# A change to a kernel

A Trainium2 kernel in Tile. Each change is traced through the code before it is run; then its result is given, and at the end why.

## The inputs

From the reference program:

~~~python
D_MODEL = 1024
BATCH = 1
SEQ = 512
DEPTH = 2
HEAD_DIM = 64
A_HEADS = 4
B_HEADS = 6
C_Q_HEADS = 6
C_KV_HEADS = 2
C_GROUP = C_Q_HEADS // C_KV_HEADS
A_W = A_HEADS * HEAD_DIM
B_W = B_HEADS * HEAD_DIM
C_W = C_Q_HEADS * HEAD_DIM
C_KV_W = C_KV_HEADS * HEAD_DIM
Q_BLOCK = 128
BAND_BLOCK = 128
SWA_WINDOW = 128
DILATED_PATTERNS = ((128, 1), (512, 4), (2048, 16))
ROPE_THETA = 10000.0
RMS_EPS = 1e-6
SPLIT_SIZES = (A_W, A_W, A_W, A_HEADS, A_W,
               B_W, B_W, B_W, B_W,
               C_W, C_KV_W, C_KV_W, C_W,
               D_MODEL, D_MODEL, D_MODEL)
IN_COLS = sum(SPLIT_SIZES)
kernel_name = "hybrid_fox_dilated_swa_gated_block"
_drawn_inputs = setup_inputs
def setup_inputs(seed: int = 0) -> dict:
    key = jax.random.key(seed)
    ks = jax.random.split(key, 10)
    f32 = jnp.float32
    x = jax.random.normal(ks[0], (BATCH, SEQ, D_MODEL), f32)
    norm_g = 1.0 + 0.05 * jax.random.normal(ks[1], (DEPTH, D_MODEL), f32)
    w_in = jax.random.normal(ks[2], (DEPTH, D_MODEL, IN_COLS), f32) * D_MODEL ** -0.5
    b_forget = 2.5 + 0.5 * jax.random.normal(ks[3], (DEPTH, A_HEADS), f32)
    sinks = 0.5 * jax.random.normal(ks[4], (DEPTH, C_Q_HEADS), f32)
    w_br_a = jax.random.normal(ks[5], (DEPTH, A_W, D_MODEL), f32) * A_W ** -0.5
    w_br_b = jax.random.normal(ks[6], (DEPTH, B_W, D_MODEL), f32) * B_W ** -0.5
    w_br_c = jax.random.normal(ks[7], (DEPTH, C_W, D_MODEL), f32) * C_W ** -0.5
    w_out = jax.random.normal(ks[8], (DEPTH, D_MODEL, D_MODEL), f32) * D_MODEL ** -0.5
    final_norm_g = 1.0 + 0.05 * jax.random.normal(ks[9], (D_MODEL,), f32)
    return {"x": x, "norm_g": norm_g, "w_in": w_in, "b_forget": b_forget, "sinks": sinks,
            "w_br_a": w_br_a, "w_br_b": w_br_b, "w_br_c": w_br_c, "w_out": w_out,
            "final_norm_g": final_norm_g}
def setup_inputs(seed=0):
    import zlib
    import numpy as np
    out = dict(_drawn_inputs(seed))
    spreads = {}
    factors = {'norm_g': 2.834, 'sinks': 8.0}
    for name, (base, spread) in spreads.items():
        noise = np.random.default_rng([zlib.crc32(name.encode()), seed]).standard_normal(out[name].shape)
        drawn = base * np.exp(spread * noise) if base else spread * noise
        out[name] = __import__('jax').numpy.asarray(drawn.astype(out[name].dtype))
    for name, factor in factors.items():
        out[name] = (out[name] * factor).astype(out[name].dtype)
    return out
~~~

## The kernel

This version passes the check below.

~~~python
from contextlib import ExitStack
import concourse.bass as bass
import concourse.tile as tile
from concourse import mybir
from concourse._compat import with_exitstack
F32 = mybir.dt.float32
F32R = mybir.dt.float32r
I32 = mybir.dt.int32
AF = mybir.ActivationFunctionType
ALU = mybir.AluOpType
P = 128
S = 512
D = 1024
L = 2
KT = 8
HD = 64
EPS = 1e-6
BIG = 1e30
COL = dict(qa=0, ka=256, va=512, fa=768, za=772, qb=1028, kb=1412, vb=1796, zb=2180,
           qc=2564, kc=2948, vc=3076, zc=3204, ga=3588, gb=4612, gc=5636)
NBR = (2, 3, 3)
CH = 520
RING = 6
def _chunks():
    out = []
    for l in range(L):
        for k in range(KT):
            out.append((("v", l, k), 512))
        for j in range(4):
            out.append((("f", l, j), 520))
        cols = []
        for n, w in (("qa", 2), ("ka", 2), ("za", 2), ("qb", 3), ("kb", 3), ("zb", 3),
                     ("qc", 3), ("kc", 1), ("zc", 3), ("ga", 8), ("gb", 8), ("gc", 8)):
            cols += [COL[n] + P * i for i in range(w)]
        for c in cols:
            for h in range(2):
                out.append((("u", l, c, h), 512))
        for br in range(3):
            for i in range(8):
                out.append((("p", l, br, i), P * NBR[br]))
        for e in range(8):
            for h in range(2):
                out.append((("o", l, e, h), 512))
    return out
def _offsets():
    off, at = {}, 0
    for key, n in _chunks():
        off[key] = (at, n)
        at += P * n
    return off, at
@with_exitstack
def tile_trunk(ctx: ExitStack, tc: tile.TileContext, xT, wpk, gT, gfT, bfg, snk,
               mask_a, mask_b, mask_c, ident_d, upper_d, cos_d, sin_d, out):
    nc = tc.nc
    off, _ = _offsets()
    sb = ctx.enter_context(tc.tile_pool(name="sb", bufs=1))
    pp = ctx.enter_context(tc.tile_pool(name="pp", bufs=1, space=bass.MemoryType.PSUM))
    ctx.enter_context(tc.manual_schedule())
    uid = [0]
    def T(shape, dt, tag, bufs=1):
        uid[0] += 1
        return sb.tile(shape, dt, tag=tag, name=f"{tag}_{uid[0]}", bufs=bufs)
    def PS(tag, bufs):
        uid[0] += 1
        return pp.tile([P, S], F32, tag=tag, name=f"{tag}_{uid[0]}", bufs=bufs)
    def mm_bank():
        return PS("mm", 3)
    def att_bank():
        return PS("att", 4)
    def pv_bank():
        return PS("pv", 1)
    def tmp():
        return T([P, S], F32, "tmp", 7)
    def rd(ap):
        return ap.bitcast(F32)
    def const(src, shape, tag):
        t = T(shape, F32, tag)
        nc.sync.dma_start(t, src)
        return t
    g_sb = T([P, L, KT], F32, "g")
    nc.scalar.dma_start(g_sb, gT)
    x1d = tc.dram_tile([P, KT, S], F32, name="x1d")
    ones = T([P, 1], F32, "ones")
    nc.vector.memset(ones, 1.0)
    items = []
    def step(pe, chunks=()):
        items.append((list(chunks), pe))
    def do(*fns):
        for fn in fns:
            if fn is not None:
                items.append((None, fn))
    def mm3(ps, wh, wl, xh, xl, first, last):
        nc.tensor.matmul(ps, wh, xh, start=first, stop=False)
        nc.tensor.matmul(ps, wh, xl, start=False, stop=False)
        nc.tensor.matmul(ps, wl, xh, start=False, stop=last)
    def unit(l, col):
        return [("u", l, col, h) for h in range(2)]
    def run_unit(HL, xh, xl):
        ps = mm_bank()
        for k in range(KT):
            wh, wl = HL[k // 4]
            c = (k % 4) * P
            mm3(ps, wh[:, c:c + P], wl[:, c:c + P], xh[k], xl[k], k == 0, k == KT - 1)
        return ps
    XH, XL = [None] * KT, [None] * KT
    st = {}
    def split_x(x, l, k, parts=1):
        XH[k] = T([P, S], F32R, f"xh{k}")
        XL[k] = T([P, S], F32R, f"xl{k}")
        g = g_sb[:, l, k:k + 1]
        w = S // parts
        for c in range(0, S, w):
            c = slice(c, c + w)
            nc.scalar.activation(XH[k][:, c], x[:, c], AF.Copy, scale=g)
        for c in range(0, S, w):
            c = slice(c, c + w)
            nc.vector.scalar_tensor_tensor(XL[k][:, c], x[:, c], g, rd(XH[k][:, c]),
                                           op0=ALU.mult, op1=ALU.subtract)
    def square_sum(x, k):
        if k == 0:
            st["acc"] = T([P, S], F32, "ys", 2)
            nc.scalar.activation(st["acc"], x, AF.Square)
        else:
            sq = tmp()
            nc.scalar.activation(sq, x, AF.Square)
            eng = nc.vector if k == KT - 1 else nc.gpsimd
            eng.tensor_tensor(st["acc"], st["acc"], sq, op=ALU.add)
    def rms_pe(_, tbs=range(4), acc="acc"):
        ps = st["ss"] = pv_bank()
        for n, tb in enumerate(tbs):
            nc.tensor.matmul(ps[:, tb:tb + 1], st[acc][:, n * P:(n + 1) * P], ones,
                             start=True, stop=True)
    def rms_post(tbs=range(4)):
        c = slice(tbs[0], tbs[-1] + 1)
        v, t, vh = (T([P, 4], F32, n)[:, c] for n in ("rv", "rt", "rh"))
        seed = T([P, 4], I32, "r0")[:, c]
        st["r"] = T([P, 4], F32, "r")
        r = st["r"][:, c]
        nc.vector.tensor_scalar(v, st["ss"][:, c], 1.0 / D, EPS, op0=ALU.mult, op1=ALU.add)
        nc.vector.tensor_scalar(seed, v.bitcast(I32), -0.5, float(0x5F3759DF), op0=ALU.mult, op1=ALU.add)
        nc.vector.tensor_scalar(vh, v, -0.5, None, op0=ALU.mult)
        y = seed.bitcast(F32)
        for _ in range(3):
            nc.vector.tensor_tensor(t, y, y, op=ALU.mult)
            nc.vector.tensor_tensor(t, t, vh, op=ALU.mult)
            nc.vector.scalar_tensor_tensor(r, t, 1.5, y, op0=ALU.add, op1=ALU.mult)
            y = r
    def rbc_pe(_, tbs=range(4)):
        ps = st["rb"] = pv_bank()
        for n, tb in enumerate(tbs):
            nc.tensor.transpose(ps[:, n * P:(n + 1) * P],
                                st["r"][:, tb:tb + 1].to_broadcast([P, P]), st["ident"])
    def rbc_post():
        rbc = st["rbc"] = T([P, S], F32, "rbc")
        nc.scalar.copy(rbc, st["rb"])
    def v_item(l, k):
        def pe(HL):
            if k == 0:
                st["vb"] = [att_bank() for _ in range(4)]
            wh, wl = HL[0]
            for tb in range(4):
                xh, xl = XH[k][:, tb * P:(tb + 1) * P], XL[k][:, tb * P:(tb + 1) * P]
                ps = st["vb"][tb]
                nc.tensor.matmul(ps, xh, wh[:, :S], start=k == 0, stop=False)
                nc.tensor.matmul(ps, xh, wl[:, :S], start=False, stop=False)
                nc.tensor.matmul(ps, xl, wh[:, :S], start=False, stop=k == KT - 1)
        step(pe, [("v", l, k)])
    def vbc_evac():
        st["VB"] = []
        for tb in range(4):
            t = T([P, 8, P], F32R, f"vb{tb}")
            ps = st["vb"][tb].rearrange("p (h d) -> p h d", h=8)
            r = st["r"][:, tb:tb + 1]
            nc.scalar.activation(t[:, :, :HD], ps, AF.Copy, scale=r)
            nc.vector.scalar_tensor_tensor(t[:, :, HD:], ps, r, rd(t[:, :, :HD]),
                                           op0=ALU.mult, op1=ALU.subtract)
            st["VB"].append(t)
    def va_item(l):
        W = 260
        def one(HL, tb, ps):
            n = 0
            for j in range(4):
                wh, wl = HL[j]
                for kk in range(2):
                    k = 2 * j + kk
                    xh, xl = XH[k][:, tb * P:(tb + 1) * P], XL[k][:, tb * P:(tb + 1) * P]
                    w = slice(kk * W, (kk + 1) * W)
                    nc.tensor.matmul(ps[:, :W], xh, wh[:, w], start=k == 0, stop=False)
                    nc.tensor.matmul(ps[:, :W], xh, wl[:, w], start=False, stop=False)
                    nc.tensor.matmul(ps[:, :W], xl, wh[:, w], start=False, stop=k == KT - 1)
        def pe(HL):
            st["va"] = []
            for tb in range(4):
                ps = att_bank() if tb == 3 else mm_bank()
                one(HL, tb, ps)
                st["va"].append(ps)
        def post():
            st["VA"] = []
            f = st["f"] = T([P, 4, 4], F32, "f")
            for tb in range(4):
                t = T([P, 4, P], F32R, f"va{tb}")
                ps = st["va"][tb]
                p3 = ps[:, :256].rearrange("p (h d) -> p h d", h=4)
                r = st["r"][:, tb:tb + 1]
                nc.vector.scalar_tensor_tensor(f[:, tb, :], ps[:, 256:260], r,
                                               st["bf"][:, 4 * l:4 * l + 4],
                                               op0=ALU.mult, op1=ALU.add)
                nc.scalar.activation(t[:, :, :HD], p3, AF.Copy, scale=r)
                nc.vector.scalar_tensor_tensor(t[:, :, HD:], p3, r, rd(t[:, :, :HD]),
                                               op0=ALU.mult, op1=ALU.subtract)
                st["VA"].append(t)
            e = T([P, 4, 4], F32, "fe")
            nc.scalar.activation(e, f, AF.Abs)
            nc.scalar.activation(e, e, AF.Exp, scale=-1.0)
            nc.scalar.activation(e, e, AF.Ln, bias=1.0)
            lf = st["lf"] = T([P, 4, 4], F32, "lf")
            nc.vector.scalar_tensor_tensor(lf, f, 0.0, e, op0=ALU.min, op1=ALU.subtract)
        return pe, post, [("f", l, j) for j in range(4)]
    def cum_pe(_):
        ps = st["cu"] = pv_bank()
        lf = st["lf"]
        o3 = ps[:, 0:16].rearrange("p (b h) -> p b h", b=4)
        nc.tensor.matmul(ps[:, 0:16], st["upper"], lf.rearrange("p b h -> p (b h)"),
                         start=True, stop=False)
        ob = ones.to_broadcast([P, P])
        for b in range(3):
            n = 3 - b
            nc.tensor.matmul(o3[:, b + 1:4, :], ob, lf[:, b:b + 1, :].to_broadcast([P, n, 4]),
                             start=False, stop=b == 2)
    def cum_post():
        c8 = T([P, 16], F32, "c8")
        ch = T([P, 16], F32R, "ch")
        cc = st["cc"] = T([P, 16, 2], F32, "cc")
        nc.vector.tensor_scalar(c8, st["cu"][:, 0:16], -8.0, None, op0=ALU.mult)
        nc.vector.tensor_copy(ch, c8)
        nc.vector.tensor_copy(cc[:, :, 0], rd(ch))
        nc.vector.tensor_tensor(cc[:, :, 1], c8, rd(ch), op=ALU.subtract)
    def crow_prep(p):
        cb = st["cb"] = T([P, 4, P], F32, "tmp", 7)
        cc = st["cc"].rearrange("p (b h) t -> p b h t", b=4)
        c4 = cb.rearrange("p b (w r) -> p b w r", w=4)
        for n, h in ((0, 2 * p + 1), (2, 2 * p)):
            nc.vector.tensor_copy(c4[:, :, n:n + 2, :],
                                  cc[:, :, h, :].unsqueeze(3).to_broadcast([P, 4, 2, 32]))
    def crow_item(p):
        def pe(_):
            ps = st["cr"] = mm_bank()
            for tb in range(4):
                nc.tensor.transpose(ps[:, tb * P:(tb + 1) * P], st["cb"][:, tb, :], st["ident"])
        def post():
            ps = st["cr"]
            nc.scalar.copy(st["K2", 2 * p][HD:, :], ps[HD:, :])
            nc.scalar.copy(st["K2", 2 * p + 1][:HD, :], ps[:HD, :])
        return pe, post
    def qk_tile():
        return T([P, S], F32R, "qk", 12)
    def plain(ps):
        t = tmp()
        nc.vector.tensor_tensor(t, ps, st["rbc"], op=ALU.mult)
        return t
    def rope_1(ps):
        t, sw = plain(ps), tmp()
        for a, b in ((0, 32), (32, 0), (64, 96), (96, 64)):
            nc.sync.dma_start(sw[a:a + 32, :], t[b:b + 32, :])
        return t, sw
    def rope_2(t, sw):
        nc.gpsimd.tensor_tensor(sw, sw, st["sin"], op=ALU.mult)
        nc.vector.tensor_tensor(t, t, st["cos"], op=ALU.mult)
        nc.vector.tensor_tensor(t, t, sw, op=ALU.add)
    def q_fill(t, h, aug):
        for o in range(2):
            a, b = slice(HD * o, HD * o + HD), slice(HD - HD * o, 2 * HD - HD * o)
            q = st["QS", h + o] = qk_tile()
            if aug:
                q2 = st["Q2", h + o] = qk_tile()
                nc.gpsimd.memset(rd(q2[b, :]), 1.0 / 32)
            nc.scalar.copy(q[a, :], t[a, :])
            nc.vector.tensor_tensor(q[b, :], t[a, :], rd(q[a, :]), op=ALU.subtract)
            if aug:
                nc.scalar.copy(q2[a, :], t[a, :])
    def k_fill(t, h, aug):
        for o in range(2):
            a, b = slice(HD * o, HD * o + HD), slice(HD - HD * o, 2 * HD - HD * o)
            kh = st["KH", h + o] = qk_tile()
            k2 = st["K2", h + o] = qk_tile()
            nc.scalar.copy(kh[a, :], t[a, :])
            nc.vector.tensor_tensor(k2[a, :], t[a, :], rd(kh[a, :]), op=ALU.subtract)
            nc.scalar.copy(kh[b, :], t[a, :])
            if not aug:
                nc.gpsimd.tensor_tensor(k2[b, :], t[a, :], rd(kh[a, :]), op=ALU.subtract)
    def qk_item(l, kind, n, h):
        rope = kind[1] != "a"
        fill = q_fill if kind[0] == "q" else k_fill
        d = {}
        def pe(HL):
            d["ps"] = run_unit(HL, XH, XL)
        def p1():
            if rope:
                d["t"], d["sw"] = rope_1(d["ps"])
            else:
                d["t"] = plain(d["ps"])
        def p2():
            fill(d["t"], h, True)
        def p3():
            rope_2(d["t"], d["sw"])
            fill(d["t"], h, False)
        return unit(l, COL[kind] + P * n), pe, p1, None if rope else p2, p3 if rope else None
    def z_item(l, kind, n, pair):
        d = {}
        def pe(HL):
            d["ps"] = run_unit(HL, XH, XL)
        def p1():
            zr = d["zr"] = tmp()
            nc.vector.scalar_tensor_tensor(zr, d["ps"], 0.25, st["rbc"], op0=ALU.mult, op1=ALU.mult)
            sz = st["sz", pair] = T([P, S], F32, "sz", 2)
            nc.scalar.activation(sz, zr, AF.Tanh, scale=2.0)
        def p2():
            sz = st["sz", pair]
            nc.vector.scalar_tensor_tensor(sz, sz, 1.0, d["zr"], op0=ALU.add, op1=ALU.mult)
        return unit(l, COL[kind] + P * n), pe, p1, p2, None
    NSB = (2, 2, 3, 4)
    def s_item(l, h):
        d = {}
        band = h >= 10
        def pe(_):
            q = st["QS", h]
            q2 = st["Q2", h] if h < 4 else q
            kv = h if not band else 100 + (h - 10) // 3
            kh, k2 = st["KH", kv], st["K2", kv]
            d["ps"] = []
            def blk(ps, i, a, n):
                qs = slice(i * P, (i + 1) * P)
                nc.tensor.matmul(ps, q[:, qs], kh[:, a:a + n], start=True, stop=False)
                nc.tensor.matmul(ps, q2[:, qs], k2[:, a:a + n], start=False, stop=True)
            if band:
                for b in range(2):
                    bank = att_bank()
                    for j in range(2):
                        i = 2 * b + j
                        blk(bank[:, j * 256:(j + 1) * 256], i, max(0, i - 1) * P, 256)
                    d["ps"] += [bank[:, 0:P] if b == 0 else bank[:, 0:256], bank[:, 256:512]]
            else:
                bank = att_bank()
                blk(bank[:, 0:256], 0, 0, 256)
                blk(bank[:, 256:512], 1, 0, 256)
                d["ps"] += [bank[:, 0:P], bank[:, 256:512]]
                for i, n in ((2, 384), (3, 512)):
                    bank = att_bank()
                    blk(bank[:, :n], i, 0, n)
                    d["ps"].append(bank[:, :n])
        def post():
            pt = st["P"] = T([P, 1280], F32, "P")
            ng = T([P, 4], F32, "ng", 2)
            den = T([P, 4], F32, "den", 2)
            at = 0
            blks = []
            for i in range(4):
                n = d["ps"][i].shape[-1]
                if band:
                    m = st["mc"][:, 256 - n:256]
                    init = st["nsnk"][:, l * 6 + h - 10:l * 6 + h - 9]
                else:
                    m = st["ma" if h < 4 else "mb"][:, 384 - P * i:512]
                    init = 3.0e38
                pb = pt[:, at:at + n]
                nc.vector.tensor_tensor_reduce(pb, d["ps"][i], m, -0.125, init, ALU.add, ALU.min,
                                               accum_out=ng[:, i:i + 1])
                nc.scalar.activation(pb, pb, AF.Exp, bias=ng[:, i:i + 1], scale=-1.0,
                                     accum_out=den[:, i:i + 1])
                blks.append(pb)
                at += n
            es = None
            if band:
                es = T([P, 4], F32, "es", 2)
                nc.scalar.activation(es, ng, AF.Exp, bias=st["snk"][:, l * 6 + h - 10:l * 6 + h - 9])
            d["x"] = (den, es, blks)
        def scale():
            den, es, blks = d["x"]
            if True:
                if band:
                    nc.vector.tensor_tensor(den, den, es, op=ALU.add)
                nc.vector.reciprocal(den, den)
                for i in range(4):
                    nc.vector.tensor_scalar(blks[i], blks[i], den[:, i:i + 1], None, op0=ALU.mult)
        return pe, post, scale
    def t_item(h):
        d = {}
        band = h >= 10
        def pe(_):
            pt = st["P"]
            def tr(ps, c, src):
                nc.tensor.transpose(ps[:, c * P:(c + 1) * P], pt[:, src * P:(src + 1) * P], st["ident"])
            if band:
                b0, b1 = att_bank(), att_bank()
                diag = lambda i: 0 if i == 0 else 2 * i
                prev = lambda i: 2 * i - 1
                for c, s in enumerate((diag(3), diag(1), prev(2))):
                    tr(b0, c, s)
                for c, s in enumerate((diag(2), prev(3), diag(0), prev(1))):
                    tr(b1, c, s)
                d["bk"] = [(b0, 384, 128), (b1, 512, 512)]
            else:
                at = (0, 1, 3, 6)
                b0, b1, b2 = att_bank(), att_bank(), att_bank()
                for i in range(4):
                    tr(b0, i, at[i])
                tr(b1, 0, at[3] + 3)
                for i in range(1, 4):
                    tr(b1, i, at[i] + 1)
                for i in range(2, 4):
                    tr(b2, i - 2, at[i] + 2)
                d["bk"] = [(b0, 512, 896), (b1, 512, 128), (b2, 256, 640)]
        def post():
            for bk, n, o in d["bk"]:
                hh = st["PH"][:, o:o + n]
                nc.scalar.copy(hh, bk[:, :n])
                nc.vector.tensor_tensor(st["PL"][:, o:o + n], bk[:, :n], rd(hh), op=ALU.subtract)
        return pe, post
    def pv_item(l, h, pair):
        d = {}
        band = h >= 10
        def pe(_):
            ps = d["ps"] = pv_bank()
            if h < 4:
                v = [st["VA"][j][:, h, :] for j in range(4)]
            else:
                n = h - 4 if not band else 6 + (h - 10) // 3
                v = [st["VB"][j][:, n, :] for j in range(4)]
            if band:
                plan = ((0, 768, 0, 256), (2, 512, 256, 256), (1, 256, 128, 256), (3, 0, 256, 256))
            else:
                plan = ((0, 896, 0, 512), (1, 256, 128, 384), (2, 640, 256, 256), (3, 0, 256, 256))
            for w, src in enumerate((st["PH"], st["PL"])):
                for m, (j, o, q, n) in enumerate(plan):
                    nc.tensor.matmul(ps[:, q:q + n], v[j], src[:, o:o + n],
                                     start=w == 0 and m == 0, stop=w == 1 and m == 3)
        o = h % 2
        def copy():
            yl = d["yl"] = tmp()
            nc.scalar.copy(yl[:HD, :], d["ps"][HD:, :])
        def plus():
            if o == 0:
                st["ys"] = T([P, S], F32, "ys", 2)
            nc.vector.tensor_tensor(st["ys"][HD * o:HD * o + HD, :], d["ps"][:HD, :], d["yl"][:HD, :], op=ALU.add)
        def rest():
            ys = st["ys"]
            nc.vector.tensor_tensor(ys, ys, st["sz", pair], op=ALU.mult)
            yh = T([P, S], F32R, "y", 12)
            yo = T([P, S], F32R, "y", 12)
            nc.scalar.copy(yh, ys)
            nc.vector.tensor_tensor(yo, ys, rd(yh), op=ALU.subtract)
            st["Y", pair] = (yh, yo)
        return pe, copy, plus, rest if o else None
    def m_item(l, br, i):
        base = (0, 2, 5)[br]
        d = {}
        def pe(HL):
            d["g"] = run_unit(HL, XH, XL)
            ps = d["p"] = mm_bank()
            wh, wl = HL[2]
            n = NBR[br]
            for kk in range(n):
                yh, yo = st["Y", base + kk]
                mm3(ps, wh[:, kk * P:(kk + 1) * P], wl[:, kk * P:(kk + 1) * P], yh, yo,
                    kk == 0, kk == n - 1)
        def p1():
            gr = d["gr"] = tmp()
            nc.vector.tensor_tensor(gr, d["g"], st["rbc"], op=ALU.mult)
            nc.scalar.activation(gr, gr, AF.Tanh, scale=0.5)
        def p2():
            gr = d["gr"]
            if br == 0:
                m = st["M", i] = T([P, S], F32, "mg", 8)
                nc.vector.scalar_tensor_tensor(m, gr, 1.0, d["p"], op0=ALU.add, op1=ALU.mult)
                return
            m = st["M", i]
            nc.vector.scalar_tensor_tensor(gr, gr, 1.0, d["p"], op0=ALU.add, op1=ALU.mult)
            if br == 1:
                nc.gpsimd.tensor_tensor(m, m, gr, op=ALU.add)
                return
            nc.vector.tensor_tensor(m, m, gr, op=ALU.add)
            pair = []
            for w in range(2):
                n = 2 * i + w
                pair.append(T([P, S], F32R, "qk", 12) if n < 12 else T([P, S], F32R, "y", 12))
            nc.scalar.copy(pair[0], m)
            nc.vector.tensor_tensor(pair[1], m, rd(pair[0]), op=ALU.subtract)
            st["MH", i], st["ML", i] = pair
        return unit(l, COL["g" + "abc"[br]] + P * i) + [("p", l, br, i)], pe, p1, p2, None
    def load_res(e):
        t = st["xr", e] = T([P, S], F32, "sz", 2)
        nc.sync.dma_start(t, xT[:, e, :])
    def o_item(e):
        d = {}
        def pe(HL):
            if e == 0:
                load_res(0)
                load_res(1)
            d["ps"] = run_unit(HL, [st["MH", i] for i in range(8)], [st["ML", i] for i in range(8)])
        def post():
            x1 = tmp()
            nc.vector.tensor_tensor(x1, d["ps"], st["xr", e], op=ALU.add)
            if e + 2 < 8:
                load_res(e + 2)
            nc.sync.dma_start(x1d[:, e, :], x1)
            split_x(x1, 1, e)
            square_sum(x1, e)
        step(pe, [("o", 0, e, h) for h in range(2)])
        do(post)
    HT = S // 2
    def load_half(n):
        hf, e = divmod(n, 8)
        t = st["xr", n] = T([P, S], F32, "sz", 2)[:, :HT]
        nc.sync.dma_start(t, x1d[:, e, hf * HT:(hf + 1) * HT])
    def last_item(hf, e):
        d = {}
        n = 8 * hf + e
        tok = slice(hf * HT, (hf + 1) * HT)
        def pe(HL):
            if n == 0:
                load_half(0)
                load_half(1)
            if hf == 0:
                st["WO", e] = HL
            ps = mm_bank()[:, :HT]
            for k in range(KT):
                wh, wl = st["WO", e][k // 4]
                c = (k % 4) * P
                mm3(ps, wh[:, c:c + P], wl[:, c:c + P], st["MH", k][:, tok], st["ML", k][:, tok],
                    k == 0, k == KT - 1)
            d["ps"] = ps
        def post():
            if hf == 0:
                st["X2", e] = T([P, S], F32, "mg", 8)
            x2 = st["X2", e][:, tok]
            nc.vector.tensor_tensor(x2, d["ps"], st["xr", n], op=ALU.add)
            if n + 2 < 16:
                load_half(n + 2)
            acc = f"acc{hf}"
            if e == 0:
                st[acc] = T([P, S], F32, "ys", 2)[:, :HT]
                nc.scalar.activation(st[acc], x2, AF.Square)
            else:
                sq = tmp()[:, :HT]
                nc.scalar.activation(sq, x2, AF.Square)
                nc.vector.tensor_tensor(st[acc], st[acc], sq, op=ALU.add)
            nc.scalar.activation(x2, x2, AF.Copy, scale=st["gf"][:, e:e + 1])
        step(pe, [("o", L - 1, e, h) for h in range(2)] if hf == 0 else ())
        do(post)
    def store_half(hf):
        rbc = T([P, S], F32, "rbc")[:, :HT]
        nc.scalar.copy(rbc, st["rb"][:, :HT])
        for g in range(4):
            o = tmp()
            for j in range(2):
                e = 2 * g + j
                x2 = st["X2", e][:, hf * HT:(hf + 1) * HT]
                ot = o[:, j * HT:(j + 1) * HT]
                if e in (5, 7):
                    nc.gpsimd.tensor_tensor(ot, x2, rbc, op=ALU.mult)
                else:
                    nc.vector.tensor_tensor(ot, st["rb"][:, :HT], x2, op=ALU.mult)
            nc.sync.dma_start(out[:, hf, 2 * g:2 * g + 2, :], o.rearrange("p (e t) -> p e t", e=2))
    def last_projection():
        h0, h1 = range(0, 2), range(2, 4)
        for e in range(8):
            last_item(0, e)
        for e in range(8):
            last_item(1, e)
            if e == 1:
                step(lambda _: rms_pe(_, h0, "acc0"))
                do(lambda: rms_post(h0))
            if e == 3:
                step(lambda _: rbc_pe(_, h0))
                do(lambda: store_half(0))
        step(lambda _: rms_pe(_, h1, "acc1"))
        do(lambda: rms_post(h1))
        step(lambda _: rbc_pe(_, h1))
        do(lambda: store_half(1))
    xs = [T([P, S], F32, "mg", 8) for _ in range(KT)]
    def solo(item):
        ch, pe, p1, p2, p3 = item
        step(pe, ch)
        do(p1, p2, p3)
    def layer(l):
        if l == 0:
            for k in range(KT):
                v_item(0, k)
        pe, post, ch = va_item(l)
        step(rms_pe)
        do(rms_post, vbc_evac)
        step(pe, ch)
        do(post)
        step(rbc_pe)
        do(rbc_post)
        def K(kind, n, h):
            return qk_item(l, kind, n, h)
        def Z(kind, n, pair):
            return z_item(l, kind, n, pair)
        def M(br, i):
            return m_item(l, br, i)
        qa = K("qa", 0, 0)
        step(qa[1], qa[0])
        step(cum_pe)
        do(cum_post, lambda: crow_prep(0), qa[2], qa[3])
        solo(K("ka", 0, 0))
        cr = crow_item(0)
        step(cr[0])
        do(cr[1])
        solo(Z("za", 0, 0))
        plan = {
            "b0": [("qa", 1, 2)],
            "a1": [("za", 1, 1)],
            "b1": [("ka", 1, 2)],
            "a2": [("qb", 0, 4)],
            "b2": [("kb", 0, 4)],
            "a3": [("zb", 0, 2)],
            "b3": [("qb", 1, 6)],
            "a4": [("kb", 1, 6)],
            "b4": [("zb", 1, 3)],
            "a5": [(0, 0)],
            "b5": [("qb", 2, 8)],
            "a6": [("kb", 2, 8)],
            "b6": [(0, 1)],
            "a7": [(0, 2)],
            "b7": [("kc", 0, 100)],
            "a8": [(0, 3)],
            "b8": [("qc", 0, 10)],
            "a9": [("zb", 2, 4)],
            "b9": [("qc", 1, 12), ("zc", 0, 5)],
            "a10": [(0, 4)],
            "b10": [("qc", 2, 14)],
            "a11": [(0, 5)],
            "b11": [(0, 6)],
            "a12": [(0, 7)],
            "b12": [(1, 0)],
            "a13": [("zc", 1, 6)],
            "b13": [(1, 1)],
            "a14": [(1, 2)],
            "b14": [("zc", 2, 7)],
            "a15": [(1, 3)],
            "b15": [(1, 4)],
            "a16": [(1, 5)],
            "b16": [(1, 6), (1, 7)],
        }
        def items_of(slot):
            out = []
            for p in plan[slot]:
                if len(p) == 2:
                    out.append(M(*p))
                else:
                    out.append((Z if p[0][0] == "z" else K)(*p))
            return out
        a3, b_prev = [], []
        for h in range(17):
            A = items_of(f"a{h}") if h else []
            B = items_of(f"b{h}")
            if h:
                tpe, tpost = t_item(h - 1)
                vpe, vcopy, vplus, vrest = pv_item(l, h - 1, (h - 1) // 2)
                step(tpe)
                do(*[it[2] for it in b_prev])
                do(tpost)
                do(*[it[3] for it in b_prev])
                do(*a3)
                if h == 2:
                    do(cr[1])
                for it in A:
                    step(it[1], it[0])
                step(vpe)
            if h < 16:
                spe, spost, sscale = s_item(l, h)
                step(spe)
            do(*[it[2] for it in A])
            if h < 16:
                do(spost)
            if h:
                do(vcopy)
            if h < 16:
                do(sscale)
            if h:
                do(vplus)
            do(*[it[3] for it in A])
            if h:
                do(vrest)
            do(*[it[4] for it in b_prev])
            a3 = [it[4] for it in A]
            if h == 1:
                do(lambda: crow_prep(1))
            if h < 16:
                for n, it in enumerate(B):
                    step(it[1], it[0])
                    if n + 1 < len(B):
                        do(it[2], it[3])
                        it = B[n] = it[:2] + (None, None) + it[4:]
                b_prev = B
                if h == 1:
                    cr = crow_item(1)
                    step(cr[0])
            else:
                for it in B:
                    solo(it)
        for i in range(8):
            solo(M(2, i))
        if l + 1 < L:
            o_item(0)
            for e in range(1, 8):
                o_item(e)
                v_item(1, e - 1)
            v_item(1, 7)
        else:
            last_projection()
    for l in range(L):
        layer(l)
    seq = [c for it in items for c in it[0] or ()]
    raw, hl = {}, {}
    ptr = dict(dma=0, split=0)
    def dma_to(n):
        while ptr["dma"] < min(n, len(seq)):
            i = ptr["dma"]
            o, w = off[seq[i]]
            t = raw[i] = T([P, CH], F32, "raw", RING)
            nc.sync.dma_start(t[:, :w], bass.AP(tensor=wpk.tensor, offset=wpk.offset + o,
                                                ap=[[w, P], [1, w]]))
            ptr["dma"] += 1
    def places(key):
        n = 2 * key[2] + key[3] if key[:2] == ("o", L - 1) else 0
        if n < RING:
            return T([P, CH], F32R, "wh", RING), T([P, CH], F32R, "wl", RING)
        if n < 10:
            t = T([P, 2 * S], F32R, f"vb{n - 6}")
            return t[:, :S], t[:, S:]
        if n < 12:
            return T([P, S], F32R, f"va{2 * n - 20}"), T([P, S], F32R, f"va{2 * n - 19}")
        return T([P, S], F32R, f"xh{n - 12}"), T([P, S], F32R, f"xl{n - 12}")
    def split_to(n):
        while ptr["split"] < min(n, len(seq)):
            i = ptr["split"]
            w = off[seq[i]][1]
            h, lo = places(seq[i])
            r = raw.pop(i)
            (nc.vector.tensor_copy if i == 0 else nc.scalar.copy)(h[:, :w], r[:, :w])
            eng = nc.vector if i < KT else nc.gpsimd
            eng.tensor_tensor(lo[:, :w], r[:, :w], rd(h[:, :w]), op=ALU.subtract)
            hl[i] = (h, lo)
            ptr["split"] += 1
    warm = T([P, 1], F32, "warm")
    nc.scalar.activation(warm, ones, AF.Exp)
    cold = T([P, S], F32R, "qk", 12)
    nc.vector.memset(rd(cold), 0.0)
    ps = pv_bank()
    for _ in range(9):
        nc.tensor.matmul(ps, cold[:, :P], cold, start=True, stop=True)
    for k in range(KT):
        nc.sync.dma_start(xs[k], xT[:, k, :])
        dma_to(min(k + 1, RING))
    split_x(xs[0], 0, 0, 2)
    split_to(1)
    split_x(xs[1], 0, 1)
    split_to(2)
    square_sum(xs[0], 0)
    nsnk = st["nsnk"] = T([P, 6 * L], F32, "nsnk")
    st["PH"] = T([P, 1408], F32R, "PH")
    st["PL"] = T([P, 1408], F32R, "PL")
    def load_consts():
        st["ident"] = const(ident_d, [P, P], "ident")
        st["cos"] = const(cos_d, [P, S], "cos")
        st["sin"] = const(sin_d, [P, S], "sin")
        st["upper"] = const(upper_d, [P, P], "upper")
        st["bf"] = const(bass.AP(tensor=bfg.tensor, offset=bfg.offset, ap=[[0, P], [1, 4 * L]]), [P, 4 * L], "bf")
        st["snk"] = const(bass.AP(tensor=snk.tensor, offset=snk.offset, ap=[[0, P], [1, 6 * L]]), [P, 6 * L], "snk")
        st["ma"] = const(mask_a, [P, S], "ma")
        st["mb"] = const(mask_b, [P, S], "mb")
        st["mc"] = const(mask_c, [P, 256], "mc")
        st["gf"] = const(gfT, [P, KT], "gf")
    pos = 0
    for n, (chunks, fn) in enumerate(items):
        if chunks is None:
            fn()
            continue
        split_to(pos + len(chunks))
        dma_to(ptr["split"] + RING)
        fn([hl.pop(i) for i in range(pos, pos + len(chunks))])
        if n < KT - 1:
            if n + 2 < KT:
                split_x(xs[n + 2], 0, n + 2)
            square_sum(xs[n + 1], n + 1)
        if n == 4:
            load_consts()
            nc.vector.tensor_scalar(nsnk, st["snk"], -1.0, None, op0=ALU.mult)
            nc.gpsimd.memset(rd(st["PH"][:, :P]), 0.0)
            nc.gpsimd.memset(rd(st["PL"][:, :P]), 0.0)
        split_to(pos + RING)
        dma_to(ptr["split"] + RING - 2)
        pos += len(chunks)
def _consts():
    import numpy as np
    q = np.arange(P)[:, None]
    dist = 384 + q - np.arange(S)[None, :]
    f = np.float32
    ma = np.where(dist >= 0, 0.0, -BIG).astype(f)
    mult = (dist <= 128).astype(np.int64) + (dist % 4 == 0) + (dist % 16 == 0)
    mb = np.where((dist >= 0) & (mult > 0), 8.0 * np.log(np.maximum(mult, 1)), -BIG).astype(f)
    dc = 128 + q - np.arange(256)[None, :]
    mc = np.where((dc >= 0) & (dc <= 127), 0.0, -BIG).astype(f)
    inv = (10000.0 ** (-np.arange(0, HD, 2) / HD)).astype(f)
    ang = inv[:, None] * np.arange(S, dtype=f)[None, :]
    c, s = np.cos(ang), np.sin(ang)
    cos = np.concatenate([c, c, c, c]).astype(f)
    sin = np.concatenate([-s, s, -s, s]).astype(f)
    return dict(mask_a=ma, mask_b=mb, mask_c=mc, ident=np.eye(P, dtype=f),
                upper=np.triu(np.ones((P, P), f)), cos=cos, sin=sin)
def _pack(w_in, w_br, w_out):
    import numpy as np
    off, total = _offsets()
    flat = np.empty(total, w_in.dtype)
    def block(a):
        n, c = a.shape[0] // P, a.shape[1]
        return a.reshape(n, P, c).transpose(1, 0, 2).reshape(-1)
    for key, (o, n) in off.items():
        kind, l = key[:2]
        if kind == "v":
            r = slice(P * key[2], P * key[2] + P)
            a = np.concatenate([w_in[l, r, COL["vb"]:COL["vb"] + 384], w_in[l, r, COL["vc"]:COL["vc"] + 128]], 1)
        elif kind == "f":
            a = w_in[l, 256 * key[2]:256 * key[2] + 256, COL["va"]:COL["va"] + 260]
        elif kind == "u":
            a = w_in[l, 512 * key[3]:512 * key[3] + 512, key[2]:key[2] + P]
        elif kind == "p":
            a = w_br[key[2]][l, :, P * key[3]:P * key[3] + P]
        else:
            a = w_out[l, 512 * key[3]:512 * key[3] + 512, P * key[2]:P * key[2] + P]
        flat[o:o + P * n] = block(a)
    return flat
def kernel(x, norm_g, w_in, b_forget, sinks, w_br_a, w_br_b, w_br_c, w_out, final_norm_g):
    import numpy as _np
    import concourse.bacc as _bacc
    import concourse.tile as _tile
    from concourse.bass_utils import run_bass_kernel_spmd as _run
    x, norm_g, w_in, b_forget, sinks, w_br_a, w_br_b, w_br_c, w_out, final_norm_g = (
        _np.asarray(a) for a in (x, norm_g, w_in, b_forget, sinks, w_br_a, w_br_b, w_br_c, w_out, final_norm_g))
    arrays = dict(
        xT=x[0].T.reshape(KT, P, S).transpose(1, 0, 2),
        wpk=_pack(w_in, (w_br_a, w_br_b, w_br_c), w_out),
        gT=norm_g.reshape(L, KT, P).transpose(2, 0, 1),
        gfT=final_norm_g.reshape(KT, P).T,
        bfg=b_forget.reshape(-1),
        snk=sinks.reshape(-1),
    )
    arrays.update(_consts())
    nc = _bacc.Bacc("TRN2", target_bir_lowering=False, num_devices=1)
    feed, args = {}, []
    for name, a in arrays.items():
        a = _np.ascontiguousarray(a)
        feed[f"in_{name}_dram"] = a
        args.append(nc.dram_tensor(f"in_{name}_dram", a.shape, mybir.dt.from_np(a.dtype), kind="ExternalInput").ap())
    args.append(nc.dram_tensor("out_0_dram", (P, 2, KT, S // 2), F32, kind="ExternalOutput").ap())
    with _tile.TileContext(nc) as tc:
        tile_trunk(tc, *args)
    r = _run(nc, [feed], core_ids=[0])
    o = r.results[0]["out_0_dram"]
    return o.transpose(1, 3, 2, 0).reshape(1, S, D)
~~~

## The check

Each version is built for the chip and then run in the instruction-level simulator with its race detector on. The run must end, and the outputs must be finite and agree with the reference within bounds. A version can fail by a data race, a semaphore race, a deadlock, NaN or inf, wrong values, a read of memory that it has not written, or a refusal by the build. The simulator fills memory that was never written with NaN and refuses most reads of bytes that still belong to an earlier tile. Tile gives a tile its slot at its first write; tiles of one tag take their slots in the order in which the code first writes them, while other ready work may be reordered; a deadlock over slots is found when the kernel is built.

## Change 1, to the kernel above

~~~diff
--- before.py
+++ after.py
@@ -70,7 +70,7 @@
     def pv_bank():
         return PS("pv", 1)
     def tmp():
-        return T([P, S], F32, "tmp", 7)
+        return T([P, S], F32, "tmp", 9)
     def rd(ap):
         return ap.bitcast(F32)
     def const(src, shape, tag):
@@ -236,7 +236,7 @@
         nc.vector.tensor_copy(cc[:, :, 0], rd(ch))
         nc.vector.tensor_tensor(cc[:, :, 1], c8, rd(ch), op=ALU.subtract)
     def crow_prep(p):
-        cb = st["cb"] = T([P, 4, P], F32, "tmp", 7)
+        cb = st["cb"] = T([P, 4, P], F32, "tmp", 9)
         cc = st["cc"].rearrange("p (b h) t -> p b h t", b=4)
         c4 = cb.rearrange("p b (w r) -> p b w r", w=4)
         for n, h in ((0, 2 * p + 1), (2, 2 * p)):
@@ -259,13 +259,13 @@
         nc.vector.tensor_tensor(t, ps, st["rbc"], op=ALU.mult)
         return t
     def rope_1(ps):
-        t, sw = plain(ps), tmp()
+        x, sw, t = plain(ps), tmp(), tmp()
         for a, b in ((0, 32), (32, 0), (64, 96), (96, 64)):
-            nc.sync.dma_start(sw[a:a + 32, :], t[b:b + 32, :])
+            nc.sync.dma_start(sw[a:a + 32, :], x[b:b + 32, :])
+        nc.gpsimd.tensor_tensor(t, x, st["cos"], op=ALU.mult)
         return t, sw
     def rope_2(t, sw):
-        nc.gpsimd.tensor_tensor(sw, sw, st["sin"], op=ALU.mult)
-        nc.vector.tensor_tensor(t, t, st["cos"], op=ALU.mult)
+        nc.vector.tensor_tensor(sw, sw, st["sin"], op=ALU.mult)
         nc.vector.tensor_tensor(t, t, sw, op=ALU.add)
     def q_fill(t, h, aug):
         for o in range(2):
@@ -445,8 +445,8 @@
         def rest():
             ys = st["ys"]
             nc.vector.tensor_tensor(ys, ys, st["sz", pair], op=ALU.mult)
-            yh = T([P, S], F32R, "y", 12)
-            yo = T([P, S], F32R, "y", 12)
+            yh = T([P, S], F32R, "y", 10)
+            yo = T([P, S], F32R, "y", 10)
             nc.scalar.copy(yh, ys)
             nc.vector.tensor_tensor(yo, ys, rd(yh), op=ALU.subtract)
             st["Y", pair] = (yh, yo)
@@ -482,7 +482,7 @@
             pair = []
             for w in range(2):
                 n = 2 * i + w
-                pair.append(T([P, S], F32R, "qk", 12) if n < 12 else T([P, S], F32R, "y", 12))
+                pair.append(T([P, S], F32R, "qk", 12) if n < 12 else T([P, S], F32R, "y", 10))
             nc.scalar.copy(pair[0], m)
             nc.vector.tensor_tensor(pair[1], m, rd(pair[0]), op=ALU.subtract)
             st["MH", i], st["ML", i] = pair
@@ -633,15 +633,15 @@
             "a11": [(0, 5)],
             "b11": [(0, 6)],
             "a12": [(0, 7)],
-            "b12": [(1, 0)],
+            "b12": [(1, 0), (1, 1)],
             "a13": [("zc", 1, 6)],
-            "b13": [(1, 1)],
-            "a14": [(1, 2)],
+            "b13": [(1, 2), (1, 3)],
+            "a14": [(1, 4)],
             "b14": [("zc", 2, 7)],
-            "a15": [(1, 3)],
-            "b15": [(1, 4)],
-            "a16": [(1, 5)],
-            "b16": [(1, 6), (1, 7)],
+            "a15": [(1, 5)],
+            "b15": [(1, 6)],
+            "a16": [(1, 7)],
+            "b16": [],
         }
         def items_of(slot):
             out = []
@@ -651,7 +651,7 @@
                 else:
                     out.append((Z if p[0][0] == "z" else K)(*p))
             return out
-        a3, b_prev = [], []
+        a3, b3, b_prev, v_prev = [], [], [], None
         for h in range(17):
             A = items_of(f"a{h}") if h else []
             B = items_of(f"b{h}")
@@ -659,15 +659,18 @@
                 tpe, tpost = t_item(h - 1)
                 vpe, vcopy, vplus, vrest = pv_item(l, h - 1, (h - 1) // 2)
                 step(tpe)
-                do(*[it[2] for it in b_prev])
                 do(tpost)
-                do(*[it[3] for it in b_prev])
-                do(*a3)
+                do(v_prev)
+                for it in b_prev:
+                    do(it[2], it[3])
                 if h == 2:
                     do(cr[1])
+                do(*a3)
+                do(*b3)
                 for it in A:
                     step(it[1], it[0])
                 step(vpe)
+                v_prev = vrest
             if h < 16:
                 spe, spost, sscale = s_item(l, h)
                 step(spe)
@@ -681,10 +684,10 @@
             if h:
                 do(vplus)
             do(*[it[3] for it in A])
-            if h:
+            if h == 16:
                 do(vrest)
-            do(*[it[4] for it in b_prev])
             a3 = [it[4] for it in A]
+            b3 = [it[4] for it in b_prev]
             if h == 1:
                 do(lambda: crow_prep(1))
             if h < 16:
~~~

### Trace

1. The diff, hunk by hunk.
 - `tmp()` and `crow_prep`: tag `tmp` goes from 7 to 9 slots.
 - `rope_1`/`rope_2`: a third tile `t`. The cos product moves to GpSimd in `rope_1`, and the sin product moves to VectorE.
 - `rest` and `m_item.p2`: tag `y` goes from 12 to 10 slots.
 - `plan`: the M(1,i) items move earlier, and `b16` is empty.
 - Loop head: new names `b3` and `v_prev`.
 - Loop top: `tpost` first, then the deferred `vrest`, then p1/p2 per B item, `cr[1]`, `a3`, `b3`.
 - Loop end: `vrest` only at h=16. The third stage of `b_prev` is saved in `b3`.

2. Space. A [P, 512] F32 tile is 2048 bytes per partition. `tmp` grows by 4096 bytes and `y` shrinks by 4096, so the sum is unchanged. Every use of `tmp` says 9, and all three uses of `y` say 10.

3. `rope_1`. The tiles are `x, sw, t = plain(ps), tmp(), tmp()`. First writes come in the order x (VectorE multiply from PSUM), sw (four DMAs), t (`nc.gpsimd.tensor_tensor(t, x, st["cos"])`). Does GpSimd touch PSUM, which the Trainium skill's PSUM page forbids? No: x, `st["cos"]` and t all come from pool `sb`. The DMAs write sw partitions 0-31, 32-63, 64-95 and 96-127, so sw is whole. `rope_2` multiplies sw by sin and adds it to t, which already holds x*cos. The value is x*cos + swapped*sin, as before. x is not overwritten, so the DMA reads and the GpSimd read of it do not clash. `cos` is loaded at n == 4, before any rope item.

4. Is the deferred `vrest` run once per pair, with the right `ys`? `vrest` is non-None when h-1 is odd, so at h = 2, 4, ..., 16. At h=2, `v_prev = vrest` is set, and it runs at the top of h=3. At h=16, `v_prev` still holds h=15's value, which is None, and `if h == 16: do(vrest)` runs pair 7 directly. `do` skips None, which covers h=1. `rest` reads `st["ys"]` when it runs. At h=3, head 2's `plus` would replace `st["ys"]`, but `do(vplus)` stands after `do(v_prev)`. So pair 0 still reads its own tile, and two `ys` slots suffice.

5. Tag `sz`, 2 slots, with each rest one trip later. Allocations against releases:
 - pair 2 (`a3`): p1 at h=3, after pair 0's rest at the top of h=3.
 - pair 3 (`b4`): p1 at the top of h=5. Pair 1's rest is also at the top of h=5, and `do(v_prev)` stands before `for it in b_prev`.
 - pair 4 (`a9`): pair 2 rested at h=7.
 - pair 5 (`b9`): p1 at h=10, pair 3 rested at h=9.
 - pair 6 (`a13`): p1 at h=13, pair 4 rested at h=11.
 - pair 7 (`b14`): p1 at h=15, pair 5 rested at h=13. Pair 6 also rests there.
 Every allocation follows the release it needs. The tight one is pair 3, and the `v_prev` line closes it.

6. Are the Y pairs ready for their readers? M(0,0) is at `a5` and reads pairs 0 and 1. Pair 1's rest runs at the top of h=5, before `for it in A: step(...)`. M(1,0) at `b12` reads pairs 2, 3, 4, and pair 4 rests at h=11. M(2,i) follows the loop, and pair 7 rests inside h=16. All names exist.

7. Tag `y` with 10 slots, counted in program order. Pair 4 at h=11: pairs 0-4 live, 10 tiles. Pair 5 at h=13: pairs 0 and 1 were last read by M(0,7) at `a12`, so 8 tiles. Pair 6 at h=15: pairs 2-6, 10 tiles. Pair 7 at h=16: would be 12 if branch 1 were unfinished. M(1,7) is at `a16`, and its matmuls stand before `do(vrest)`, so pairs 2-4 are released and the count is 6. The old plan had M(1,6) and M(1,7) after that rest; the new plan moves them. M(2,6) and M(2,7) add four tiles (n = 12..15) to pairs 5-7: 10. In layer 1, pair 0 comes at h=3, after `o_item(7)` has read the layer 0 tiles. The fit is exact, without a cycle.

8. Plan coverage of branch 1: `b12` 0 and 1, `b13` 2 and 3, `a14` 4, `a15` 5, `b15` 6, `a16` 7. All eight appear once. M(1,i) needs `st["M", i]` from M(0,i), and M(0,7) is finished in h=12's A part, before `b12`.

9. PSUM tag `mm`, 3 banks. An M item takes two. At `b12`, M(1,0) takes two; `do(it[2], it[3])` empties both before M(1,1) takes two. Those are emptied at the top of h=13, before `zc` in A. A items are emptied before B steps. At h=2 the banks of `b1` and `cr` are emptied before A. Does moving the p1 calls behind `tpost` block the transposes? `tpe` uses `att`, and `tpost` needs no `mm` release. Closed.

10. Third stages one trip later. kb0 (`b2`): p1 at h=3, p3 at the top of h=4, before `step(spe)` for head 4. qb1 and kb1: h=5, used at 6. qb2 and kb2: h=7, used at 8. kc (`b7`): h=9. qc0 (`b8`): p1 at h=9, p3 at the top of h=10, and head 10 scores later in h=10. qc1: p1 at h=9; its entry in `b_prev` keeps `it[4]`, saved at h=10, run at h=11. qc2: h=12, used at 14. No rope item is left in `b3` at the loop's end.

11. Tag `qk`, 12 slots. ka1 fills at h=2 with heads 0 and 1 scored: 4 + 4 live. At h=5 head 4 has been scored, so at most 3 tiles of head 5 remain, plus kb1's 4 and qb1's 2: 9. Band phase: kc's 4 and at most 6 QS tiles. M(2,0..5) takes 12 after all scores. It fits.

12. `cr[1]` writes `st["K2", 2]` and `st["K2", 3]`. They are made by ka1's p2, run in the `b_prev` loop just above `if h == 2`. Good.

13. Tag `tmp`, 9 slots, worst program-order count. Top of h=3: t and sw of qb0 (2) plus x, sw, t of kb0: 5. Top of h=4: kb0's 2 plus qb1's 3: 5. A rope item in A at h=4 begins after `b3`: qb1's 2 plus 3. End of h=9: qc0's 2 plus qc1's 3, and fewer than 9 with a `yl`. Then h=10: 4 pending plus `zr`: 5. No allocation needs a release behind it.

14. Weight order: `seq` is built from `items`, and offsets go by key, so the reordered chunks follow. No step has more than 3 chunks, below RING. An empty `b16` only drops two items.

15. Forecast. No fault has been found. The riskiest access is pair 7's write of `yh` into a ring of 10. It closes because `"a16": [(1, 7)]` is stepped before `if h == 16: do(vrest)`. Next is pair 3's `sz`, closed by `do(v_prev)` before the `b_prev` loop. The version is expected to pass.

Verdict before the run: it passes the check (chance of passing: 92 in 100).

### Result

The version passed the check.

## Why change 1 passed

A near version deadlocked:

~~~text
DeadlockException: Deadlock detected!
Tile raw_350_1538 (needed by I-1539, InstDMACopy from kernel.py::726) is waiting for a slot of tag 'raw' of pool 'sb' (bufs=6); all of that tag's slots are held by raw_301_1308, raw_302_1310, raw_309_1354, raw_310_1356, raw_339_1481, raw_340_1483.
Tile sz_330_1451 (needed by I-1452, InstActivation from kernel.py::316) is waiting for a slot of tag 'sz' of pool 'sb' (bufs=2); all of that tag's slots are held by sz_210_887, sz_280_1210.
If the tiles on a line above must be live at the same time, raise bufs= for their tag or give some of them another tag.
  line 861, in kernel: with _tile.TileContext(nc) as tc:
~~~

From that version to this one:

~~~diff
--- before.py
+++ after.py
@@ -661,7 +661,7 @@
                 step(tpe)
                 do(tpost)
+                do(v_prev)
                 for it in b_prev:
                     do(it[2], it[3])
-                do(v_prev)
                 if h == 2:
                     do(cr[1])
~~~

The risky place is tag `sz`, which has 2 slots. Zb pair 3 sits in `b4`, so its p1 runs at the top of h=5, while pairs 1 and 2 hold both slots. Pair 1's slot is freed only by its `vrest`, which this change defers from the end of h=4 to the top of h=5. `do(v_prev)` stands before `for it in b_prev:`, so the multiply reading `st["sz", pair]` is queued ahead of pair 3's work.

The near version had `do(v_prev)` after that loop. Its message shows `sz_330_1451`, an InstActivation, waiting while `sz_210_887` and `sz_280_1210` hold both slots; likely these are pair 3's Tanh against pairs 1 and 2. Pair 3's p2 on VectorE needs that Tanh, and pair 1's freeing multiply came behind p2 on the same in-order queue, so the wait closed on itself. The `raw` line of the message is likely downstream.

The rule comes from the code and the message: under `tc.manual_schedule()`, when no other slot of the tag can come free, a slot's release must be written ahead of the instructions on the same queue that depend on the tile waiting for that slot. The kernel before the change ran `vrest` inside h=4, ahead of h=5's p1. The kernel's `tc.manual_schedule()`, under which each engine issues its instructions in the order written, supports the cycle.

On a chip. No chip run of this version is shown, and a pass in the simulator leaves that open.

The trace in hindsight. The forecast was right. Step 5 decided it: it named pair 3 as the tight `sz` allocation and `do(v_prev)` before the `b_prev` loop as the closing line, which is exactly the line the near version had elsewhere. Step 14 is false: "No step has more than 3 chunks". The `va_item` step carries 4, `("f", l, j)` for four j; that is still below RING = 6. The recounts of `y` (10, 8, 10, 6, 10), `qk` and `tmp` hold. The pass settles the doubts over slots in `y`, `qk`, `tmp` and `mm` for the build and simulator only. No step rested on left-out lines.

To carry over. When a change defers the last reader of a small ring's tile to a later trip, check for each allocation in that trip that the deferred reader is written before it, and before any same-queue instruction that depends on the new tile.
